# A change to a kernel

A Trainium2 kernel in raw Bass. Each change is traced through the code before it is run; then its result is given, and at the end why.

## The inputs

From the reference program:

~~~python
D_MODEL = 1024
BATCH = 1
SEQ = 256
DEPTH = 2
CHUNK = 64
D_MIX = D_MODEL
D_LRU = D_MIX // 2
LRU_BLOCKS = 8
LRU_BLOCK = D_LRU // LRU_BLOCKS
CONV_WIDTH = 4
LRU_C = 8.0
D_ATTN = D_MIX - D_LRU
HEAD_DIM = 64
N_Q_HEADS = D_ATTN // HEAD_DIM
N_KV_HEADS = 2
Q_PER_KV = N_Q_HEADS // N_KV_HEADS
D_KV = N_KV_HEADS * HEAD_DIM
WINDOW = 128
WINDOW_CHUNKS = WINDOW // CHUNK
BAND = WINDOW_CHUNKS * CHUNK
ROT_DIM = HEAD_DIM // 4
ROPE_THETA = 500000.0
MASK_VALUE = -1e30
OFF_GATE = D_LRU
OFF_Q = 2 * D_LRU
OFF_K = OFF_Q + D_ATTN
OFF_V = OFF_K + D_KV
D_IN = OFF_V + D_KV
D_FF = 2816
N_EXPERTS = 8
TOP_K = 2
D_FF_EXPERT = 2816
MOE_BLOCK = 256
N_DENSE = (DEPTH + 1) // 2
N_MOE = DEPTH // 2
DEEPNORM_ALPHA = (2 * DEPTH) ** 0.25
DEEPNORM_BETA = (8 * DEPTH) ** -0.25
LN_EPS = 1e-5
kernel_name = 'hybrid_rglru_swa_moe_deepnorm'
F32 = jnp.float32
~~~

The reference program's inputs, by name, type and shape:

~~~text
x: float32 [1, 256, 1024]
ln1_g: float32 [2, 1024]
ln1_b: float32 [2, 1024]
w_in: float32 [2, 1024, 1792]
conv_w: float32 [2, 4, 512]
conv_b: float32 [2, 512]
lru_wa: float32 [2, 8, 64, 64]
lru_ba: float32 [2, 512]
lru_wx: float32 [2, 8, 64, 64]
lru_bx: float32 [2, 512]
lru_lambda: float32 [2, 512]
attn_sink: float32 [2, 8]
w_out: float32 [2, 1024, 1024]
ln2_g: float32 [2, 1024]
ln2_b: float32 [2, 1024]
ffn_w_gate: float32 [1, 1024, 2816]
ffn_w_up: float32 [1, 1024, 2816]
ffn_w_down: float32 [1, 2816, 1024]
router_w: float32 [1, 1024, 8]
router_b: float32 [1, 8]
exp_w_gate: float32 [1, 8, 1024, 2816]
exp_w_up: float32 [1, 8, 1024, 2816]
exp_w_down: float32 [1, 8, 2816, 1024]
~~~

## The kernel

This version passes the check below. Parts that the changes do not touch are left out, as marked.

~~~python
from contextlib import ExitStack
import numpy as np
import concourse.bass as bass
from concourse import mybir
F32 = mybir.dt.float32
F32R = mybir.dt.float32r
I32 = mybir.dt.int32
U32 = mybir.dt.uint32
ALU = mybir.AluOpType
ACT = mybir.ActivationFunctionType
AX = mybir.AxisListType.X
P = 128
T = 256
NT = T // P
D = 1024
KT = D // P
DEPTH = 2
# ... lines 18 to 20 left out
HD = 64
# ... lines 22 to 27 left out
NCH = F // FC
NE = 8
ALPHA = float((2 * DEPTH) ** 0.25)
EPS = 1e-5
BIG = 1.0e6
PW = 2048
# ... lines 34 to 36 left out
SLOTS = RAW + 1
SEQ = [*range(RING, RAW), *range(RING), RAW]
SPLIT = 3
HW = PW // 2
MIXP = 11
FFP = 3 * NCH
STREAM = 2 * MIXP + FFP
# ... lines 44 to 58 left out
GATHER_AFTER = {17: 0, 20: 1}
# ... lines 60 to 78 left out
FIRST_GATHER_AFTER = {25: 0, 28: 1}
NTAB = NJ + EXTRA + 1
def piece_of(m):
    J, i = divmod(m, FFP)
    return CLASSES[J], J // 2, i
def home(J, i):
    if isinstance(J, int):
        r, at = divmod(J * FFP + i, SLOTS)
# ... lines 87 to 90 left out
    return s, J * (16 * FFP // RING) + 16 * (STREAM // RING + loads - NJ * FFP // RING + i // RING + 1)
def place(p):
    if p < STREAM:
        return p % RING, 16 * (p // RING + 1)
    return home(0, p - STREAM)
# ... lines 96 to 101 stand in the diff
    def __init__(self, eng, sem):
        self.eng, self.sem, self.base, self.k = eng, sem, 0, 0
    def link(self, ins):
        self.mark(ins)
        self.settle()
    def mark(self, ins):
        self.k += 1
        ins.then_inc(self.sem, 1)
    def settle(self):
        self.eng.wait_ge(self.sem, self.base + self.k)
def build(nc, W, x_d, par_d, wbd_d, gb_d, cst_d, rt_d, out_d):
    with ExitStack() as ctx:
        def sb(name, shape, dt=F32):
            return ctx.enter_context(nc.sbuf_tensor(name, shape, dt))
        def sem(name):
            return ctx.enter_context(nc.semaphore(name))
        raw, low = [], []
        for s in range(RAW):
            with nc.sbuf_tensor(f"raw{s}", [P, PW], F32) as raw_piece:
                raw.append(raw_piece)
            low.append(sb(f"low{s}", [P, PW], F32R))
        whi = sb("whi", [P, SPLIT, PW], F32R)
        with nc.sbuf_tensor("x", [P, NT, D], F32) as x:
            pass
        xl = sb("xl", [P, NT, D], F32R)
        with nc.sbuf_tensor("ah", [P, KT * T], F32R) as ah:
            pass
        xgh = sb("xgh", [P, KT, P], F32R)
        xg = sb("xg", [P, KT, 2 * NARROW])
        with nc.sbuf_tensor("al", [P, KT * T], F32R) as al:
            pass
        xgl = sb("xgl", [P, KT, P], F32R)
# ... lines 134 to 137 left out
        ident = sb("ident", [P, P])
# ... lines 139 to 141 left out
        sm = sb("sm", [P, 5, 16])
        bnst = sb("bnst", [P, NT, 2, 6])
        mv = sb("mv", [P, NT, 2])
        rstd = sb("rstd", [P, NT])
        eps = sb("eps", [P, 1])
        extra_i = sb("extra_i", [P, 1], I32)
        jobs_i = sb("jobs_i", [P, NTAB], I32)
# ... lines 149 to 156 stand in the diff
        yh = sb("yh", [P, D], F32R)
        with nc.sbuf_tensor("yl", [P, D], F32R) as yl:
            pass
        xr = sb("xr", [P, D])
        with nc.sbuf_tensor("xT", [P, KT, T], F32) as xT:
            pass
        xh = sb("xh", [P, NT, D], F32R)
        tabs = sb("tabs", [P, 688])
        acc = sb("acc", [P, NT, D])
        with nc.sbuf_tensor("spare", [P, PW], F32) as spare:
# ... lines 167 to 171 left out
        def region(first, n, pat=None, **kw):
# ... lines 173 to 185 left out
        gb = region(6160, 2048, pat="p (a n) -> p a n", a=2)
# ... lines 187 to 192 left out
        hs = region(0, NT * FC, pat="p (t n) -> p t n", t=NT)
        tri = rtab[:, 0:P]
# ... lines 195 to 201 stand in the diff
        lg = small(0, 16, "p (t e) -> p t e", t=NT)
        mx8 = small(16, 16, "p (t e) -> p t e", t=NT)
# ... lines 204 to 216 left out
        def tab(first, n=NE):
# ... lines 218 to 222 left out
        off, part, ej = (tab(80 + 20 * i, NTAB) for i in range(3))
# ... lines 224 to 230 left out
        bank = ctx.enter_context(nc.psum_tensor("bank", [P, 8, 512], F32))
# ... lines 232 to 235 left out
        def low_of(p):
            return low_slot(place(p)[0])
# ... lines 238 to 242 left out
        used = sem("piece_used")
# ... lines 244 to 247 left out
        wbd_in = sem("wbd_in")
        gb_in = sem("gb_in")
# ... lines 250 to 255 stand in the diff
        u_sb = sem("u_sb")
        uc_rdy = sem("uc_rdy")
# ... lines 258 to 271 left out
        yl_rdy = sem("yl_rdy")
        s_ps = sem("s_ps")
# ... lines 274 to 280 stand in the diff
        hTh0_rdy = sem("hTh_rdy_last_chunk_tile0")
        hTl0_rdy = sem("hTl_rdy_last_chunk_tile0")
        eps_rdy = sem("eps_rdy")
        xTa_rdy = sem("xTa_rdy")
        xTb_rdy = sem("xTb_rdy")
        yh_sb = sem("yh_sb")
        acc0_rdy = sem("acc0_rdy")
# ... lines 288 to 297 left out
        var_rdy = sem("var_rdy")
        std_rdy = sem("std_rdy")
# ... lines 300 to 328 left out
        xgh_rdy = sem("xgh_rdy")
        xgl_rdy = sem("xgl_rdy")
# ... lines 331 to 341 left out
        def xbank(t, g):
            return 6 * t + g
        @block.sync
        def _(sp):
# ... lines 346 to 352 left out
            with sp.Fori(1, rounds) as r:
                for s in range(RING):
                    sp.wait_ge(used, r * (2 * RING) + 2 * (s + 1 - RING))
                    sp.dma_start(raw[s][:, :], W[bass.ds(r * RING + s, 1)].rearrange("a p n -> (a p) n")
                                 ).then_inc(raw_in[s], 16)
            for m in range(NJ * FFP):
                s = SEQ[m % SLOTS]
                if FREE <= m < RAW:
                    sp.wait_ge(used, 2 * (STREAM + m - RAW + 1))
                elif m == RAW:
                    sp.wait_ge(o_ps, 2 * DEPTH)
                elif m >= SLOTS:
                    kind, n, i = piece_of(m - SLOTS)
                    if kind == "W":
                        sp.wait_ge(used, 2 * (STREAM + n * FFP + i + 1))
# ... lines 368 to 398 left out
        def _(pool):
# ... lines 400 to 402 left out
            def low(p):
                for h in range(2):
                    pool.wait_ge(hi_rdy, 2 * p + h + 1)
                    nc.gpsimd.tensor_tensor(low_of(p)[:, h * HW:(h + 1) * HW], piece_slot(place(p)[0])[:, h * HW:(h + 1) * HW],
                                            whi[:, p % SPLIT, h * HW:(h + 1) * HW].bitcast(F32),
                                            ALU.subtract).then_inc(pool_lo, 1)
# ... lines 409 to 484 left out
            for l in range(DEPTH):
                if l:
                    pool.wait_ge(x_rdy, 4 * l * NT)
                pool.dma_start(scr[:, 0:1024], wbd_d[l]).then_inc(wbd_in, 16)
                if l == DEPTH - 1:
                    pool.wait_ge(ylru_rdy, 2 * DEPTH)
                    pool.dma_start(rtab[:], rt_d).then_inc(rt_in, 16)
                pool.wait_ge(pt_ps, 4 * (l + 1))
# ... lines 493 to 498 stand in the diff
                    low(POOL_PIECES[1])
                else:
                    job_tables()
                    pool.wait_ge(freed, LAST_SPARE + (NJ // 2 - 1) * FFP + 1)
                    pool.dma_start(gbx.rearrange("p a n -> p (a n)"), gb_d[3]).then_inc(gb_in, 16)
                    pool.wait_ge(gb_in, 16 * 4)
# ... lines 505 to 509 left out
        def _(pe):
            def piece(p, h=1):
                if p in POOL_PIECES:
                    pe.wait_ge(pool_lo, 2 * POOL_PIECES.index(p) + h + 1)
                else:
                    pe.wait_ge(lo_rdy, 2 * p + h + 1)
            def transpose_x(ph, t, groups=(0, 1)):
                for g in groups:
                    if ph == 0:
                        pe.wait_ge(x_in[t], 16)
                        pe.wait_ge(ident_in, 16)
                    else:
                        pe.wait_ge(x_rdy, 2 * (NT * (ph - 1) + t) + g + 1)
                    for k in range(4):
# ... lines 524 to 529 stand in the diff
                    nc.tensor.matmul(bank[:, b, :], src[:, 0:P], src, start=True, stop=True)
            def split_ready(ph, t, g):
                pe.wait_ge(xTl_rdy, 4 * ph + 2 * t + g + 1)
            def three(out, sh, sl, mh, ml, first, last):
                nc.tensor.matmul(out, sh, mh, start=first, stop=False, skip_group_check=True)
                nc.tensor.matmul(out, sh, ml, start=False, stop=False, skip_group_check=True)
                return nc.tensor.matmul(out, sl, mh, start=False, stop=last, skip_group_check=True)
            def mixer(l):
# ... lines 538 to 542 left out
                def channels(p, b):
                    piece(p)
                    wh, wl = wslot(p)
                    for c in range(2):
                        for k in range(KT):
                            last = three(bank[:, b, c * T:(c + 1) * T], wh[:, k, c * P:(c + 1) * P],
                                         wl[:, k, c * P:(c + 1) * P], xTh[:, k, :], xTl[:, k, :], k == 0, k == KT - 1)
                            if c and k % 4 == 3:
                                last.then_inc(used, 1)
                def queries(half, t, ks=range(4)):
                    p = p0 + half
                    for k in ks:
# ... lines 555 to 559 left out
                        if t == NT - 1 and k % 2:
                            last.then_inc(used, 1)
                def rows(p, b, t):
                    wh, wl = wslot(p)
                    for k in range(KT):
# ... lines 565 to 568 left out
                        if t == NT - 1 and k % 4 == 3:
                            last.then_inc(used, 1)
                def gates(cp):
                    pe.wait_ge(wbd_in, 16 * (l + 1))
                    pe.wait_ge(uc_rdy, CT * l + 2 * cp + 2)
                    for g in range(2):
                        b = cp if g == 0 else 7 - cp
                        for c in range(2):
                            last = nc.tensor.matmul(bank[:, b, c * T:(c + 1) * T], wbd[:, g, 2 * cp + c, :],
                                                    uc[:, 2 * cp + c, :], start=True, stop=True)
                        last.then_inc(gate_ps, 1)
                if l == 0:
                    pe.wait_ge(warm_rdy, 1)
# ... lines 582 to 589 stand in the diff
                    queries(0, 0, range(2, 4))
                    queries(0, 1)
# ... lines 592 to 604 left out
                def heads(j):
                    return lambda t, k: (xTh[:, 2 * j + k, t * P:(t + 1) * P], xTl[:, 2 * j + k, t * P:(t + 1) * P])
# ... lines 607 to 656 left out
                def second(k, t, ns=(0, 1)):
                    piece(p0 + 8, k)
                    last = downmm((p0 + 8) % SPLIT, low_of(p0 + 8), k, heads(1)(t, k), False, False, t, ns)
                    if t == NT - 1 and 1 in ns:
                        last.then_inc(used, 1)
# ... lines 662 to 687 left out
                second(1, 1, (1,))
                for t in range(NT):
# ... lines 690 to 696 stand in the diff
                    last = downmm(p % SPLIT, low_of(p), k, act_t(t, k), first and k == 0, last_piece and k == 1, t)
# ... lines 698 to 704 stand in the diff
                wl = wlow[:, k * HW:(k + 1) * HW]
                for n in ns:
                    nc.tensor.matmul(bank[:, 2 + 2 * t + n, :], sh, wh[:, n * 512:(n + 1) * 512], start=st, stop=False,
                                     skip_group_check=True)
                for n in ns:
                    nc.tensor.matmul(bank[:, 2 + 2 * t + n, :], sh, wl[:, n * 512:(n + 1) * 512], start=False,
                                     stop=False, skip_group_check=True)
                for n in ns:
                    last = nc.tensor.matmul(bank[:, 2 + 2 * t + n, :], sl, wh[:, n * 512:(n + 1) * 512], start=False,
                                            stop=en, skip_group_check=True)
                return last
            def gate_up(slot, wlow, half, k, th, tl, t, b):
                wh = whi[:, slot, k * 512:(k + 1) * 512]
                wl = wlow[:, k * 512:(k + 1) * 512]
# ... lines 719 to 724 stand in the diff
                        last = nc.tensor.transpose(bank[:, 6 + t, k * P:(k + 1) * P], src(t, k), ident[:])
                last.then_inc(hT_ps, 1)
            def dense():
                def gate_up_tile(i, half, t):
                    for k in range(4):
# ... lines 730 to 739 left out
                        if t == NT - 1 and k % 2:
                            last.then_inc(used, 1)
# ... lines 742 to 753 left out
                for i, (kind, c) in enumerate(FFORDER[:T_MID]):
                    if i < 2:
                        continue
                    for t in range(NT):
                        if kind == "D":
                            if t == 0:
                                pe.wait_ge(hTl_rdy, c + 1)
                                if c == 0:
# ... lines 762 to 768 stand in the diff
                            gate_up_tile(i, "AB".index(kind), t)
                    if i in T_AFTER:
                        turn_h(T_AFTER[i])
                def part(c):
                    hh, hl = hbuf[c % 2]
                    return lambda t, k: (hh[:, t, k * P:(k + 1) * P], hl[:, t, k * P:(k + 1) * P])
                def half(p, k, c, t):
                    piece(p, k)
                    last = downmm(p % SPLIT, low_of(p), k, part(c)(t, k), False, c == NCH - 1 and k == 1, t)
                    if t == NT - 1:
                        last.then_inc(used, 1)
                def turn_last(t):
                    pe.wait_ge(h_rdy, NT * (NCH - 1) + t + 1)
                    for k in range(2):
                        last = nc.tensor.transpose(bank[:, 6 + t, k * P:(k + 1) * P], hs[:, t, k * P:(k + 1) * P],
                                                   ident[:])
# ... lines 785 to 787 left out
                turn_last(0)
                half(p, 0, NCH - 2, 0)
# ... lines 790 to 800 stand in the diff
                    for t in range(NT):
                        last = nc.tensor.matmul(bank[:, 4 + b, k * P:(k + 1) * P], x[:, t, kk * P:(kk + 1) * P],
# ... lines 803 to 824 left out
            def scatter_narrow(t):
                for n in range(2):
                    r = slice(n * NARROW, (n + 1) * NARROW)
                    nc.tensor.matmul(bank[:, 4 + n, :], ST[r, t, :], yh[r, 0:512], start=True, stop=False,
                                     skip_group_check=True)
                for n in range(2):
                    r = slice(n * NARROW, (n + 1) * NARROW)
                    nc.tensor.matmul(bank[:, 4 + n, :], ST[r, t, :], yl[r, 0:512], start=False, stop=True,
                                     skip_group_check=True).then_inc(sc_ps, 1)
            def narrow_piece(kind, c, slot, h, at):
                w = piece_slot(slot)
                for k in (2 * h, 2 * h + 1):
                    if kind == "D":
                        n = k % 2
                        last = nc.tensor.matmul(bank[n * NARROW:(n + 1) * NARROW, 2, :],
# ... lines 840 to 842 left out
                                                skip_group_check=True)
# ... lines 844 to 846 left out
                    for n in range(2):
                        last = nc.tensor.matmul(
                            bank[n * NARROW:(n + 1) * NARROW, c % 2, 0:FC].rearrange("p (a n) -> p a n", a=2),
                            xg[:, kk, at:at + NARROW], gu[:, :, n * P:(n + 1) * P], start=kk == 0, stop=kk == KT - 1,
                            skip_group_check=True)
                return last
            def between(i, J, wide, wide_before, first):
# ... lines 854 to 875 left out
                halves = FIRST_GATHER_AFTER if first else GATHER_AFTER
# ... lines 877 to 884 left out
            def wide_job(J, n, first):
# ... lines 886 to 888 left out
                for i, (kind, c) in enumerate(FFORDER):
                    slot = (STREAM + n * FFP + i) % SPLIT
                    wl = low_slot(home(J, i)[0])
                    for h in range(2):
                        pe.wait_ge(lo_rdy, 2 * (STREAM + n * FFP + i) + h + 1)
                        if kind == "D":
                            if h == 0:
                                if c == 0:
                                    if first:
                                        pe.wait_ge(cnt_rdy, 1)
                                    else:
                                        pe.wait_ge(yl_sb, J)
                                pe.wait_ge(hTl_rdy, NCH + n * NCH + c + 1)
# ... lines 902 to 907 stand in the diff
                                last = gate_up(slot, wl, "AB".index(kind), k, xgh, xgl, 0, c % 2)
                        last.then_inc(used, 1)
# ... lines 910 to 914 left out
            def narrow_job(J, n, wide_before, event, at):
# ... lines 916 to 926 left out
                for i, (kind, c) in enumerate(FFORDER):
                    slot, there = home(J, i)
                    pe.wait_ge(raw_in[slot], there)
# ... lines 930 to 943 left out
                    between(i, J, False, wide_before, False)
# ... lines 945 to 965 stand in the diff
                pe.wait_ge(mk_rdy, 1)
# ... lines 967 to 974 left out
            mixer(1)
# ... lines 976 to 981 stand in the diff
                    extra = pe.value_load(extra_i[0:1, 0:1], min_val=0, max_val=EXTRA)
# ... lines 983 to 1001 left out
        def _(act):
            act.dma_start(ident[:], cst_d[:, 0:P]).then_inc(ident_in, 16)
            def hi_half(p, h):
# ... lines 1005 to 1008 left out
                if p >= SPLIT:
                    act.wait_ge(used, 2 * (p - SPLIT) + h + 1)
# ... lines 1011 to 1015 left out
            def split_x(ph, t, groups=(0, 1)):
                for g in groups:
                    act.wait_ge(xT_ps, 4 * ph + 2 * t + g + 1)
# ... lines 1019 to 1021 left out
            def std(ph, then_hi):
                for t in range(NT):
                    act.wait_ge(var_rdy, NT * ph + t + 1)
                    if ph == 0:
                        act.wait_ge(eps_rdy, 1)
                    nc.scalar.activation(rstd[:, t:t + 1], mv[:, t, 1:2], ACT.Sqrt, bias=eps[:, 0:1]).then_inc(std_rdy, 1)
                    if t == 0 and then_hi:
# ... lines 1029 to 1040 stand in the diff
                    split_x(0, 0, (0,))
                    hi_half(0, 0)
# ... lines 1043 to 1047 left out
                    nc.scalar.activation(nsp[:, 2], nsp[:, 1], ACT.Exp, scale=-1.0).then_inc(nsp_e, 1)
                hi(p0 + 2)
                def rows_out(j, b, o):
                    act.wait_ge(used, 2 * (p0 + j + 1))
# ... lines 1052 to 1065 left out
                act.wait_ge(used, 2 * (p0 + 2))
# ... lines 1067 to 1069 left out
                for j in range(2):
                    act.wait_ge(used, 2 * (p0 + j + 3))
# ... lines 1072 to 1079 left out
                for g in range(2):
                    for c in (2 * g, 2 * g + 1):
                        nc.scalar.activation(avec[:, c, :], ri[:, 0, c, :], ACT.Exp, scale=nsp[:, 0, l, c:c + 1])
                    for c in (2 * g, 2 * g + 1):
                        last = nc.scalar.activation(tmp[:, c, :], ri[:, 0, c, :], ACT.Tanh,
                                                    scale=nsp[:, 1, l, c:c + 1])
                    last.then_inc(at_rdy, 1)
                nc.scalar.activation(junk[:, 7 + l:8 + l], ident[:, 0:1], ACT.Sqrt)
                def gelu(j):
                    act.wait_ge(used, 2 * (p0 + 6 + j))
# ... lines 1090 to 1108 left out
                for b in range(4):
                    act.wait_ge(s_max, 5 * l + b + 1)
                    for r in range(4):
                        n = 4 * b + r
                        last = nc.scalar.activation(pr[:, b, r, :], bank[:, SB[b], r * P:(r + 1) * P], ACT.Exp,
                                                    bias=sm[:, 1, n:n + 1], scale=0.125, accum_out=sm[:, 2, n:n + 1])
# ... lines 1115 to 1132 left out
            def dense():
# ... lines 1134 to 1144 left out
                for i in range(FFP):
# ... lines 1146 to 1148 left out
                    if i in H_AT:
# ... lines 1150 to 1152 left out
                        for t in range(0 if c else 1, NT):
                            if c == NCH - 1 and t == 0:
                                act.wait_ge(gu0_ps, 2)
                            else:
                                act.wait_ge(used, 2 * (MIXP + STEP[("B", c)] + 1))
# ... lines 1158 to 1160 left out
                    if i < NT:
                        act.wait_ge(x_rdy, 2 * (i + 1))
                        for n in range(2):
                            nc.scalar.activation(bank[:, 2 + 2 * i + n, :], x[:, i, n * 512:(n + 1) * 512], ACT.Copy,
                                                 scale=ALPHA).then_inc(seed_rdy, 1)
# ... lines 1166 to 1172 left out
                    if i == T_MID:
                        nc.scalar.activation(junk[:, 1:2], ident[:, 0:1], ACT.Sqrt)
# ... lines 1175 to 1177 left out
            mixer(1)
            nc.scalar.activation(junk[:, 6:7], ident[:, 0:1], ACT.Exp)
# ... lines 1180 to 1185 stand in the diff
                    if event is None:
                        act.wait_ge(xg0_ps, b + 1)
                    else:
                        act.wait_ge(xg_ps, 2 * event + b + 1)
                    nc.scalar.activation(xgh[:, 4 * b:4 * b + 4], bank[:, 4 + b, :].rearrange("p (k s) -> p k s", k=4),
                                         ACT.Copy).then_inc(xgh_rdy, 1)
# ... lines 1192 to 1202 left out
            def expert_split(J, n, i, h):
# ... lines 1204 to 1206 left out
                act.wait_ge(used, 2 * (q - SPLIT) + h + 1)
# ... lines 1208 to 1218 left out
            def wide_job(J, n, first):
# ... lines 1220 to 1222 left out
                def silu(c):
                    act.wait_ge(used, 2 * (STREAM + n * FFP + STEP[("B", c)] + 1))
# ... lines 1225 to 1249 left out
            def narrow_job(J, n, wide_before, next_wide, event):
# ... lines 1251 to 1259 left out
                for i in range(FFP):
                    if i == 0:
                        if wide_before:
                            act.wait_ge(used, 2 * (STREAM + (n + 1) * FFP))
# ... lines 1264 to 1296 left out
            for t in range(NT):
                act.wait_ge(mean_last, t + 1)
                nc.scalar.activation(dump.rearrange("p (b n) -> p b n", b=2), bank[:, LB[2 * t]:LB[2 * t] + 2, :],
                                     ACT.Square, bias=mv[:, t, 0:1], accum_out=mv[:, t, 1:2]).then_inc(ss_last, 1)
                act.wait_ge(ss_last, t + 1)
                nc.scalar.activation(rstd[:, t:t + 1], mv[:, t, 1:2], ACT.Sqrt, bias=eps[:, 0:1],
                                     scale=1.0 / D).then_inc(std_rdy, 1)
            act.wait_ge(rs_rdy, 1)
            for n in range(2):
                act.wait_ge(xc_rdy, n + 1)
                nc.scalar.activation(acc[:, 0, n * 512:(n + 1) * 512], bank[:, LB[n], :], ACT.Copy,
                                     scale=rstd[:, 0:1]).then_inc(xs_rdy, 1)
# ... lines 1309 to 1312 left out
        def _(dve):
            chain = Steps(dve, dve_step)
            link = chain.link
            V = nc.vector
            def lo_half(p, h):
                after_pool = h == 0 and p - 1 in POOL_PIECES
                if after_pool:
                    dve.wait_ge(pool_lo, 2 * POOL_PIECES.index(p - 1) + 2)
                dve.wait_ge(hi_rdy, 2 * p + h + 1)
                V.tensor_tensor(low_of(p)[:, h * HW:(h + 1) * HW], piece_slot(place(p)[0])[:, h * HW:(h + 1) * HW],
                                whi[:, p % SPLIT, h * HW:(h + 1) * HW].bitcast(F32),
                                ALU.subtract).then_inc(lo_rdy, 3 if after_pool else 1)
            def lo(p):
                for h in range(2):
                    lo_half(p, h)
            def split_x(ph, t, groups=(0, 1)):
                for g in groups:
                    dve.wait_ge(xTh_rdy, 4 * ph + 2 * t + g + 1)
                    V.tensor_tensor(xTl[:, 4 * g:4 * g + 4, t * P:(t + 1) * P],
# ... lines 1332 to 1354 stand in the diff
                def scale(t):
                    dve.wait_ge(var_rdy, NT * ph + t + 1)
                    dve.wait_ge(gb_in, 16 * (ph + 1))
                    for y, at in halves(t):
                        chain.mark(V.scalar_tensor_tensor(y, y, mv[:, t, 0:1], gb[:, 0, at], ALU.subtract, ALU.mult))
                    dve.wait_ge(std_rdy, NT * ph + t + 1)
                    link(V.reciprocal(rstd[:, t:t + 1], rstd[:, t:t + 1]))
# ... lines 1362 to 1367 stand in the diff
                if ph == 0:
# ... lines 1369 to 1381 stand in the diff
                link(V.tensor_scalar(nsp[:, 0], lam, -1.0, None, ALU.mult))
                V.tensor_tensor(nsp[:, 1], nsp[:, 0], lam, ALU.max).then_inc(nsp_rdy, 1)
# ... lines 1384 to 1398 left out
            def mixer(l):
# ... lines 1400 to 1408 left out
                dve.wait_ge(dve_step, chain.base + chain.k)
# ... lines 1410 to 1424 left out
                for j in range(2):
                    dve.wait_ge(u_sb, 2 * l + j + 1)
                    for tap in range(TAPS):
                        for c in (2 * j, 2 * j + 1):
                            w = pl[:, tap * CT + c:tap * CT + c + 1]
                            src = up[:, c, 1 + tap:1 + tap + T]
                            if tap == 0:
                                V.tensor_scalar(uc[:, c, :], src, w, pl[:, TAPS * CT + c:TAPS * CT + c + 1],
                                                ALU.mult, ALU.add).then_inc(chain.sem, 1)
                                chain.k += 1
                            else:
                                dve.wait_ge(chain.sem, chain.base + chain.k - 1)
                                ins = V.scalar_tensor_tensor(uc[:, c, :], src, w, uc[:, c, :], ALU.mult, ALU.add)
                                if tap == TAPS - 1:
                                    ins.then_inc(uc_rdy, 1)
                                    if c % 2 == 0:
                                        dve.wait_ge(chain.sem, chain.base + chain.k)
                                else:
                                    ins.then_inc(chain.sem, 1)
# ... lines 1444 to 1448 left out
                heads = qkv[:, :, 0:10 * HD].rearrange("p t (h d) -> p t h d", h=10)
# ... lines 1450 to 1496 left out
                dve.wait_ge(used, 2 * (p0 + 7))
# ... lines 1498 to 1530 left out
                for g in range(2):
                    lo_half(p0 + 9, g)
                    dve.wait_ge(yh_rdy, 3 * l + 2 + g)
                    V.tensor_tensor(xTl[:, 4 + 2 * g:6 + 2 * g, :], bank[:, g, :].rearrange("p (r t) -> p r t", r=2),
                                    xTh[:, 4 + 2 * g:6 + 2 * g, :].bitcast(F32), ALU.subtract).then_inc(yl_rdy, 1)
                lo(p0 + 10)
                dve.wait_ge(used, 2 * (p0 + 9))
# ... lines 1538 to 1541 left out
            def dense():
                def low_h(c):
                    dve.wait_ge(hTh_rdy, c + 1)
                    hh, hl = hbuf[c % 2]
                    V.tensor_tensor(hl, bank[:, 6:8, 0:FC], hh.bitcast(F32), ALU.subtract).then_inc(hTl_rdy, 1)
                def low_last(t):
# ... lines 1548 to 1552 left out
                    V.tensor_tensor(hl[:, t, :], bank[:, 6 + t, 0:FC], hh[:, t, :].bitcast(F32),
                                    ALU.subtract).then_inc(hTl_rdy if t else hTl0_rdy, 1)
                for i in range(FFP):
# ... lines 1556 to 1565 left out
                    lo_half(MIXP + i + 2, 0)
                    if i == T_MID:
                        low_last(1)
                    lo_half(MIXP + i + 2, 1)
                norm(1, MIXP + FFP)
# ... lines 1571 to 1577 stand in the diff
                                 rb.unsqueeze(1).broadcast_to([P, NT, NE]), ALU.add))
            for t in range(NT):
                chain.mark(V.max(mx8[:, t, :], lg[:, t, :]))
            chain.settle()
            for t in range(NT):
                chain.mark(V.max_index(ix8[:, t, :].bitcast(U32), mx8[:, t, :], lg[:, t, :]))
            chain.settle()
            V.tensor_tensor(tw[:, 0, :], mx8[:, :, 1], mx8[:, :, 0], ALU.subtract).then_inc(tw_in, 1)
# ... lines 1586 to 1594 left out
            def tables():
# ... lines 1596 to 1601 left out
                for t in range(NT):
                    link(V.tensor_scalar(wt_e[:, t], oh[:, 0, t, :], tw[:, 2, t:t + 1], None, ALU.mult))
                    ins = V.scalar_tensor_tensor(wt_e[:, t], oh[:, 1, t, :], tw[:, 3, t:t + 1], wt_e[:, t],
# ... lines 1605 to 1613 left out
                        ins = V.tensor_scalar(S[:, t, n:2 * n], iota[:, 0:n], more[t], None, ALU.is_equal)
                ins.then_inc(S_rdy, 1)
# ... lines 1616 to 1623 stand in the diff
            def add_up(count, t, n, b, w):
                dve.wait_ge(sc_ps, count)
                sl = acc[:, t, n * 512:(n + 1) * 512]
                V.scalar_tensor_tensor(sl, bank[:, b, :], w, sl, ALU.mult, ALU.add).then_inc(acc_rdy, 1)
            def expert_split(n, i, h):
# ... lines 1629 to 1632 left out
                V.tensor_tensor(low_slot(s)[:, h * HW:(h + 1) * HW], piece_slot(s)[:, h * HW:(h + 1) * HW],
                                whi[:, q % SPLIT, h * HW:(h + 1) * HW].bitcast(F32), ALU.subtract).then_inc(lo_rdy, 1)
            def y_low(J, wide_before):
                dve.wait_ge(yh_sb, J)
                if wide_before:
                    V.tensor_tensor(yl[:], bank[:, 2:4, :].rearrange("p b n -> p (b n)"), yh[:].bitcast(F32),
                                    ALU.subtract).then_inc(yl_sb, 1)
                else:
                    V.tensor_tensor(yl[:, 0:512], bank[:, 2, :], yh[:, 0:512].bitcast(F32),
                                    ALU.subtract).then_inc(yl_sb, 1)
            def wide_job(J, n, first):
# ... lines 1644 to 1646 left out
                def low_h(c):
                    dve.wait_ge(hTh_rdy, NCH + n * NCH + c + 1)
                    V.tensor_tensor(htl[:, c % 2, :], bank[:, 6, 0:FC], hth[:, c % 2, :].bitcast(F32),
                                    ALU.subtract).then_inc(hTl_rdy, 1)
# ... lines 1651 to 1696 left out
                        for h in range(2):
                            expert_split(n + 1, i, h)
# ... lines 1699 to 1706 stand in the diff
                    dve.wait_ge(tab_rdy, 3)
                if CLASSES[J] == "W":
# ... lines 1709 to 1723 left out
            chain.sem, chain.base, chain.k = dve_tail, 0, 0
# ... lines 1725 to 1736 left out
            dve.wait_ge(gb_in, 16 * 4)
            dve.wait_ge(mean_last, NT)
            for t in range(NT):
                dve.wait_ge(std_rdy, NT * 3 + t + 1)
                V.reciprocal(rstd[:, t:t + 1], rstd[:, t:t + 1]).then_inc(rs_rdy, 1)
                for n in range(2):
                    y = bank[:, LB[2 * t + n], :]
                    ins = V.scalar_tensor_tensor(y, y, mv[:, t, 0:1], gbx[:, 0, n * 512:(n + 1) * 512],
# ... lines 1745 to 1751 left out
            for n in range(2):
                V.scalar_tensor_tensor(acc[:, 1, n * 512:(n + 1) * 512], bank[:, LB[2 + n], :], rstd[:, 1:2],
                                       gbx[:, 1, n * 512:(n + 1) * 512], ALU.mult, ALU.add).then_inc(x_rdy, 1)
def pack_weights(v):
    W = np.empty((NPIECE, P, PW), np.float32)
    at = 0
# ... lines 1758 to 1790 left out
def kernel(**inputs):
# ... lines 1792 to 1809 left out
    gb = np.empty((2 * DEPTH, P, 2, D), np.float32)
    for l in range(DEPTH):
        for a in range(2):
            gb[2 * l + a, :, 0] = v[f"ln{a + 1}_g"][l]
            gb[2 * l + a, :, 1] = v[f"ln{a + 1}_b"][l]
    cst = np.zeros((P, P + 64), np.float32)
    cst[:, 0:P] = np.eye(P)
    inv = (500000.0 ** (-np.arange(0, ROT, 2, dtype=np.float32) / np.float32(ROT))).astype(np.float32)
    ang = (np.arange(T, dtype=np.float32)[:, None] * inv[None, :]).reshape(NT, P, ROT // 2)
# ... lines 1819 to 1830 stand in the diff
    arrays = {k: np.ascontiguousarray(a) for k, a in arrays.items()}
    aps = [nc.dram_tensor(k, a.shape, F32, kind="ExternalInput").ap() for k, a in arrays.items()]
    out = nc.dram_tensor("out_d", (NT, P, D), F32, kind="ExternalOutput").ap()
    build(nc, *aps, out)
    r = run(nc, [arrays], core_ids=[0])
    return r.results[0]["out_d"].reshape(1, T, D)
~~~

## The check

Each version is built for the chip and then run in the instruction-level simulator with its race detector on. The run must end, and the outputs must be finite and agree with the reference within bounds. A version can fail by a data race, a semaphore race, a deadlock, NaN or inf, wrong values, a read of memory that it has not written, or a refusal by the build. The simulator fills memory that was never written with NaN and refuses most reads of bytes that still belong to an earlier tile.

## Change 1, to the kernel above

~~~diff
--- before.py
+++ after.py
@@ -96,6 +96,7 @@
 WARM = {"start": 8, "x1": 5, "mixer": 0, "dense": 0, "last_mixer": 0, "tile": 4, "tile2": 2, "split": 3, "rank": 7,
         "slots": 3}
 POOL_PIECES = (MIXP + 1, MIXP + FFP + 1)
+RTW = 3 * P + KT * NE + NE + 2 * KT
 CHANW = TAPS * CT + 4 * CT
 PARW = CHANW + 2 * NH
 class Steps:
@@ -149,8 +150,8 @@
         junk = sb("junk", [P, 11])
         with nc.sbuf_tensor("scr", [P, 10384], F32) as scr:
             pass
-        rtab = sb("rtab", [P, 3 * P + KT * NE + NE])
-        msc = sb("msc", [P, 272])
+        rtab = sb("rtab", [P, RTW])
+        msc = sb("msc", [P, 256])
         S = sb("S", [P, NT, P], F32R)
         ST = sb("ST", [P, NT, P], F32R)
         he = sb("he", [P, FC])
@@ -195,7 +196,9 @@
         ones = rtab[:, P:2 * P]
         iota = rtab[:, 2 * P:3 * P]
         rw = rtab[:, 3 * P:3 * P + KT * NE]
-        rb = rtab[:, 3 * P + KT * NE:]
+        rb = rtab[:, 3 * P + KT * NE:3 * P + KT * NE + NE]
+        gainT = rtab[:, RTW - 2 * KT:RTW - KT]
+        shiftT = rtab[:, RTW - KT:RTW]
         def small(first, n, pat=None, **kw):
             r = msc[:, first:first + n]
             return r.rearrange(pat, **kw) if pat else r
@@ -250,6 +253,7 @@
         rt_in = sem("rt_in")
         warm_rdy = sem("warm_rdy")
         x_rdy = sem("x_rdy")
+        x1_step = sem("x1_times_gain")
         xT_ps = sem("xT_ps")
         xTh_rdy = sem("xTh_rdy")
         xTl_rdy = sem("xTl_rdy")
@@ -274,7 +278,10 @@
         s_max = sem("s_max")
         s_exp = sem("s_exp")
         es_rdy = sem("es_rdy")
-        y0_ps = sem("y0_ps")
+        y_ps = sem("y_ps_tile_half")
+        z_rdy = sem("centred_scaled_half0_rdy")
+        z1_rdy = sem("centred_scaled_half1_rdy")
+        nm_rdy = sem("minus_mean_over_std_rdy")
         seed_rdy = sem("seed_rdy")
         res_rdy = sem("res_rdy")
         hT0_ps = sem("hT_ps_last_chunk_tile0")
@@ -493,6 +500,14 @@
                 pool.dma_start(gb.rearrange("p a n -> p (a n)"), gb_d[2 * l]).then_inc(gb_in, 16)
                 if l == 0:
                     low(POOL_PIECES[0])
+                if l == DEPTH - 1:
+                    pool.wait_ge(gb_in, 16 * 3)
+                    for n in range(2):
+                        h = slice(n * 512, (n + 1) * 512)
+                        pool.wait_ge(xT_ps, 12 + 2 + n + 1)
+                        nc.gpsimd.tensor_tensor(x[:, 1, h], x[:, 1, h], gb[:, 0, h], ALU.mult).then_inc(x1_step, 1)
+                        pool.wait_ge(x1_step, n + 1)
+                        nc.gpsimd.tensor_tensor(x[:, 1, h], x[:, 1, h], gb[:, 1, h], ALU.add).then_inc(x_rdy, 1)
                 pool.wait_ge(x_rdy, 2 * NT * (2 * l + 1))
                 if l == 0:
                     pool.dma_start(gb.rearrange("p a n -> p (a n)"), gb_d[1]).then_inc(gb_in, 16)
@@ -524,6 +539,12 @@
                         last = nc.tensor.transpose(bank[:, xbank(t, g), k * P:(k + 1) * P],
                                                    x[:, t, (4 * g + k) * P:(4 * g + k + 1) * P], ident[:])
                     last.then_inc(xT_ps, 1)
+            def transpose_z(g):
+                pe.wait_ge(z1_rdy if g else z_rdy, 1)
+                for k in range(4):
+                    last = nc.tensor.transpose(bank[:, xbank(1, g), k * P:(k + 1) * P],
+                                               x[:, 1, (4 * g + k) * P:(4 * g + k + 1) * P], ident[:])
+                last.then_inc(xT_ps, 1)
             quiet = htl[:, :, :].rearrange("p t n -> p (t n)")
             def keep_warm(n, b, src=ah[:, 4 * T:4 * T + 512]):
                 for _ in range(n):
@@ -582,8 +603,8 @@
                     keep_warm(WARM["start"], 6, quiet)
                 else:
                     keep_warm(WARM["dense"], 6)
-                transpose_x(2 * l, 0)
                 if l == 0:
+                    transpose_x(0, 0)
                     keep_warm(WARM["x1"], 5, quiet)
                     queries(0, 0, range(2))
                     transpose_x(0, 1)
@@ -690,7 +711,10 @@
                     pe.wait_ge(res_rdy, 4 * l + 2 * t + 2)
                     for j in range(2, 4):
                         pe.wait_ge(yl_rdy, 4 * l + j + 1)
-                        down(p0 + 7 + j, heads(j), False, j == 3, t)
+                        if j == 3 and l == DEPTH - 1:
+                            down_last(p0 + 10, heads(j), t, 2 * l)
+                        else:
+                            down(p0 + 7 + j, heads(j), False, j == 3, t)
             def down(p, act_t, first, last_piece, t):
                 for k in range(2):
                     piece(p, k)
@@ -698,7 +722,19 @@
                     if t == NT - 1:
                         last.then_inc(used, 1)
                 if last_piece and t == 0:
-                    last.then_inc(y0_ps, 1)
+                    last.then_inc(y_ps, 1)
+            def down_last(p, act_t, t, ph):
+                order = [(0, 0), (0, 1), (1, 0), (1, 1)] if t or ph == 1 else [(0, 0), (1, 0), (0, 1), (1, 1)]
+                for n, k in order:
+                    if n == 0:
+                        piece(p, k)
+                    last = downmm(p % SPLIT, low_of(p), k, act_t(t, k), False, k == 1, t, (n,))
+                    if t == NT - 1 and n == 1:
+                        last.then_inc(used, 1)
+                    elif k == 1:
+                        last.then_inc(y_ps, 1)
+                    if t == NT - 1 and (n, k) in ((0, 1), (1, 0)):
+                        transpose_x(ph + 1, 0, (n,))
             def downmm(slot, wlow, k, parts, st, en, t, ns=(0, 1)):
                 sh, sl = parts
                 wh = whi[:, slot, k * HW:(k + 1) * HW]
@@ -719,6 +755,18 @@
                 kk = 4 * half + k
                 return three(bank[:, b, :], th[:, kk, t * P:(t + 1) * P], tl[:, kk, t * P:(t + 1) * P],
                              wh, wl, kk == 0, kk == KT - 1)
+            def first_products(slot, wlow):
+                wh = [whi[:, slot, k * 512:(k + 1) * 512] for k in range(2)]
+                pe.wait_ge(xgh_rdy, 1)
+                for k in range(2):
+                    nc.tensor.matmul(bank[:, 0, :], xgh[:, k, :], wh[k], start=k == 0, stop=False, skip_group_check=True)
+                    nc.tensor.matmul(bank[:, 0, :], xgh[:, k, :], wlow[:, k * 512:(k + 1) * 512], start=False, stop=False,
+                                     skip_group_check=True)
+                pe.wait_ge(xgl_rdy, 1)
+                for k in range(2):
+                    last = nc.tensor.matmul(bank[:, 0, :], xgl[:, k, :], wh[k], start=False, stop=False,
+                                            skip_group_check=True)
+                return last
             def transpose_h(src, nt):
                 for t in range(nt):
                     for k in range(2):
@@ -762,7 +810,7 @@
                                     pe.wait_ge(seed_rdy, 2 * NT)
                             hh, hl = hbuf[c % 2]
                             down(MIXP + i, lambda t, k: (hh[:, t, k * P:(k + 1) * P], hl[:, t, k * P:(k + 1) * P]),
-                                 False, c == NCH - 1, t)
+                                 False, False, t)
                         else:
                             if kind == "A":
                                 pe.wait_ge(h_rdy, NT * (c - 1) + t + 1)
@@ -790,11 +838,11 @@
                 turn_last(1)
                 half(p, 1, NCH - 2, 0)
                 pe.wait_ge(hTl0_rdy, 1)
-                down(p + 1, part(NCH - 1), False, True, 0)
+                down_last(p + 1, part(NCH - 1), 0, 1)
                 half(p, 0, NCH - 2, 1)
                 half(p, 1, NCH - 2, 1)
                 pe.wait_ge(hTl_rdy, NCH)
-                down(p + 1, part(NCH - 1), False, True, 1)
+                down_last(p + 1, part(NCH - 1), 1, 1)
             def gather_first(b):
                 for k in range(4):
                     kk = 4 * b + k
@@ -902,6 +950,10 @@
                             last = downmm(slot, wl, h, (hth[:, c % 2, h * P:(h + 1) * P], htl[:, c % 2, h * P:(h + 1) * P]),
                                           c == 0 and h == 0, c == NCH - 1 and h == 1, 0)
                         else:
+                            if first and i == 0 and h == 0:
+                                last = first_products(slot, wl)
+                                last.then_inc(used, 1)
+                                continue
                             if c == 0 and h == 0:
                                 pe.wait_ge(xgl_rdy, 2 * n + "AB".index(kind) + 1)
                             for k in (2 * h, 2 * h + 1):
@@ -945,21 +997,21 @@
             def router():
                 def logits(t):
                     for g in range(2):
-                        if t == 1 and g == 1:
-                            pe.wait_ge(xTb_rdy, 1)
-                        else:
-                            pe.wait_ge(xTa_rdy, 2 * t + g + 1)
+                        if t == 0:
+                            pe.wait_ge(xTa_rdy, g + 1)
                         for k in range(4 * g, 4 * g + 4):
+                            if t:
+                                pe.wait_ge(xTb_rdy if g else xTa_rdy, k % 4 + 1 + 2 * (1 - g))
                             last = nc.tensor.matmul(bank[:, 3, (3 + t) * NE:(4 + t) * NE], xT[:, k, t * P:(t + 1) * P],
                                                     rw[:, k * NE:(k + 1) * NE], start=k == 0, stop=k == KT - 1)
                     last.then_inc(lg_ps, 1)
                 keep_warm(WARM["last_mixer"], 6)
-                transpose_x(3, 0)
                 pe.wait_ge(rt_in, 16)
                 keep_warm(WARM["tile"], 3, quiet)
                 logits(0)
                 keep_warm(WARM["tile2"], 6, quiet)
-                transpose_x(3, 1)
+                transpose_z(0)
+                transpose_z(1)
                 keep_warm(WARM["split"], 4, quiet)
                 logits(1)
                 keep_warm(WARM["rank"], 4)
@@ -976,6 +1028,7 @@
             router()
             pe.wait_ge(S_rdy, 1)
             for b in range(2):
+                pe.wait_ge(x_rdy, 2 * NT * (2 * DEPTH - 1) - 1 + b)
                 gather_first(b)
             for J in range(NJ):
                 if J == NJ - 2:
@@ -1029,12 +1082,21 @@
                         hi_half(then_hi, 1)
                     if ph < 2:
                         split_x(ph + 1, t)
-                    if ph == 2:
-                        for g in range(2 - t):
-                            act.wait_ge(xT_ps, 12 + 2 * t + g + 1)
-                            nc.scalar.activation(xT[:, 4 * g:4 * g + 4, t * P:(t + 1) * P],
-                                                 bank[:, xbank(t, g), :].rearrange("p (k t) -> p k t", k=4),
+                    if ph == 2 and t == 0:
+                        for g in range(2):
+                            act.wait_ge(xT_ps, 12 + g + 1)
+                            nc.scalar.activation(xT[:, 4 * g:4 * g + 4, 0:P],
+                                                 bank[:, xbank(0, g), :].rearrange("p (k t) -> p k t", k=4),
                                                  ACT.Copy).then_inc(xTa_rdy, 1)
+                    elif ph == 2:
+                        act.wait_ge(nm_rdy, 1)
+                        nc.scalar.activation(x[:, 1, 512:D], bank[:, 5, :], ACT.Identity, bias=mv[:, 0, 0:1],
+                                             scale=rstd[:, 1:2]).then_inc(z1_rdy, 1)
+                        act.wait_ge(rt_in, 16)
+                        act.wait_ge(xT_ps, 12 + 3)
+                        for k in range(4):
+                            nc.scalar.activation(xT[:, k, P:T], bank[:, xbank(1, 0), k * P:(k + 1) * P], ACT.Identity,
+                                                 bias=shiftT[:, k:k + 1], scale=gainT[:, k:k + 1]).then_inc(xTa_rdy, 1)
             def mixer(l):
                 p0 = l * (MIXP + FFP)
                 if l == 0:
@@ -1180,6 +1242,7 @@
             act.wait_ge(tw_in, 1)
             nc.scalar.activation(tw[:, 1, :], tw[:, 0, :], ACT.Exp).then_inc(tw_e, 1)
             for t in range(NT):
+                act.wait_ge(x_rdy, 2 * NT * (2 * DEPTH - 1))
                 nc.scalar.activation(acc[:, t, :], x[:, t, :], ACT.Copy, scale=ALPHA).then_inc(acc0_rdy, 1)
             def rows_wide(event):
                 for b in range(2):
@@ -1332,23 +1395,27 @@
                                     bank[:, xbank(t, g), :].rearrange("p (k t) -> p k t", k=4),
                                     xTh[:, 4 * g:4 * g + 4, t * P:(t + 1) * P].bitcast(F32),
                                     ALU.subtract).then_inc(xTl_rdy, 1)
-            def copy_x(t):
-                dve.wait_ge(xT_ps, 12 + 2 * t + 2)
-                V.tensor_copy(xT[:, 4:8, t * P:(t + 1) * P],
-                              bank[:, xbank(t, 1), :].rearrange("p (k t) -> p k t", k=4)).then_inc(xTb_rdy, 1)
+            def copy_z():
+                dve.wait_ge(rt_in, 16)
+                dve.wait_ge(xT_ps, 12 + 4)
+                for k in range(4, KT):
+                    V.tensor_scalar(xT[:, k, P:T], bank[:, xbank(1, 1), (k - 4) * P:(k - 3) * P], gainT[:, k:k + 1],
+                                    shiftT[:, k:k + 1], ALU.mult, ALU.add).then_inc(xTb_rdy, 1)
             def halves(t):
                 return [(bank[:, 2 + 2 * t + n, :], slice(n * 512, (n + 1) * 512)) for n in range(2)]
             def residual(t):
                 for y, at in halves(t):
                     V.scalar_tensor_tensor(y, x[:, t, at], ALPHA, y, ALU.mult, ALU.add).then_inc(res_rdy, 1)
             def norm(ph, last_piece):
-                def sums(t):
-                    if t == 0:
-                        dve.wait_ge(y0_ps, ph + 1)
-                    else:
-                        dve.wait_ge(used, 2 * last_piece)
-                    for n, (y, at) in enumerate(halves(t)):
-                        chain.mark(V.bn_stats(bnst[:, t, n, :], y))
+                def sums(t, ns=(0, 1)):
+                    for n in ns:
+                        if t == 0:
+                            dve.wait_ge(y_ps, 3 * ph + n - 1 if ph else 1)
+                        elif ph and n == 0:
+                            dve.wait_ge(y_ps, 3 * ph + 1)
+                        else:
+                            dve.wait_ge(used, 2 * last_piece)
+                        chain.mark(V.bn_stats(bnst[:, t, n, :], halves(t)[n][0]))
                 def stats(t):
                     chain.settle()
                     V.bn_aggr(mv[:, t, :], bnst[:, t].rearrange("p a b -> p (a b)")).then_inc(var_rdy, 1)
@@ -1362,6 +1429,15 @@
                     for y, at in halves(t):
                         V.scalar_tensor_tensor(x[:, t, at], y, rstd[:, t:t + 1], gb[:, 1, at],
                                                ALU.mult, ALU.add).then_inc(x_rdy, 1)
+                def centre_and_scale():
+                    dve.wait_ge(var_rdy, NT * ph + 2)
+                    dve.wait_ge(std_rdy, NT * ph + 2)
+                    link(V.reciprocal(rstd[:, 1:2], rstd[:, 1:2]))
+                    V.scalar_tensor_tensor(mv[:, 0, 0:1], mv[:, 1, 0:1], -1.0, rstd[:, 1:2], ALU.mult,
+                                           ALU.mult).then_inc(nm_rdy, 1)
+                    y, at = halves(1)[0]
+                    V.tensor_scalar(x[:, 1, at], y, mv[:, 1, 0:1], rstd[:, 1:2], ALU.subtract,
+                                    ALU.mult).then_inc(z_rdy, 1)
                 sums(0)
                 stats(0)
                 scale(0)
@@ -1369,13 +1445,17 @@
                     lo_half(last_piece, 1)
                 if ph < 2:
                     split_x(ph + 1, 0)
-                sums(1)
-                stats(1)
-                scale(1)
-                if ph < 2:
+                    sums(1)
+                    stats(1)
+                    scale(1)
                     split_x(ph + 1, 1)
                 else:
-                    copy_x(1)
+                    sums(1, (0,))
+                    lo_half(STREAM, 0)
+                    sums(1, (1,))
+                    stats(1)
+                    centre_and_scale()
+                    copy_z()
             def softplus():
                 dve.wait_ge(par_in, 16)
                 lam = par[:, :, TAPS * CT + 3 * CT:TAPS * CT + 4 * CT]
@@ -1571,7 +1651,6 @@
             mixer(0)
             dense()
             mixer(1)
-            lo_half(STREAM, 0)
             dve.wait_ge(lg_ps, NT)
             dve.wait_ge(rt_in, 16)
             link(V.tensor_tensor(lg[:], bank[:, 3, 3 * NE:5 * NE].rearrange("p (t e) -> p t e", t=NT),
@@ -1616,8 +1695,8 @@
             def low_x(t):
                 dve.wait_ge(xh_rdy, t + 1)
                 V.tensor_tensor(xl[:, t, :], x[:, t, :], xh[:, t, :].bitcast(F32), ALU.subtract).then_inc(xl_rdy, 1)
-            def rows_wide(J, n):
-                for b in range(2):
+            def rows_wide(J, n, halves_of_rows=(0, 1)):
+                for b in halves_of_rows:
                     dve.wait_ge(xgh_rdy, 2 * n + b + 1)
                     V.tensor_tensor(xgl[:, 4 * b:4 * b + 4], bank[:, 4 + b, :].rearrange("p (k s) -> p k s", k=4),
                                     xgh[:, 4 * b:4 * b + 4].bitcast(F32), ALU.subtract).then_inc(xgl_rdy, 1)
@@ -1699,8 +1778,10 @@
             one_hot([ps_e[:, t, FIRST:FIRST + 1] for t in range(NT)], WIDE)
             lo_half(STREAM, 1)
             tables()
-            rows_wide(0, 0)
-            lo(STREAM + 1)
+            rows_wide(0, 0, (0,))
+            lo_half(STREAM + 1, 0)
+            rows_wide(0, 0, (1,))
+            lo_half(STREAM + 1, 1)
             dve.wait_ge(acc0_rdy, NT)
             for J in range(NJ):
                 if J == 1:
@@ -1819,12 +1900,14 @@
     tab = cst[:, P:].reshape(P, NT, 2, 2, ROT // 2)
     for a, fn in enumerate((np.cos, np.sin)):
         tab[:, :, a] = fn(ang).transpose(1, 0, 2)[:, :, None, :]
-    rt = np.zeros((P, 3 * P + KT * NE + NE), np.float32)
+    rt = np.zeros((P, RTW), np.float32)
     rt[:, 0:P] = np.triu(np.ones((P, P)), 1)
     rt[:, P:2 * P] = 1.0
     rt[:, 2 * P:3 * P] = np.arange(P)
     rt[:, 3 * P:3 * P + KT * NE] = v["router_w"][0].reshape(KT, P, NE).transpose(1, 0, 2).reshape(P, KT * NE)
-    rt[:, 3 * P + KT * NE:] = v["router_b"][0]
+    rt[:, 3 * P + KT * NE:RTW - 2 * KT] = v["router_b"][0]
+    rt[:, RTW - 2 * KT:RTW - KT] = v["ln1_g"][1].reshape(KT, P).T
+    rt[:, RTW - KT:] = v["ln1_b"][1].reshape(KT, P).T
     nc = bacc.Bacc("TRN2", target_bir_lowering=False, num_devices=1, dynamic_dma_scratch_size=1024)
     arrays = {"W": W, "x_d": x, "par_d": par, "wbd_d": wbd.reshape(DEPTH, P, 1024),
               "gb_d": gb.reshape(2 * DEPTH, P, 2 * D), "cst_d": cst, "rt_d": rt}
~~~

### Trace

1. Diff, in order.
- Constants, `rtab`, `msc`: `RTW` = 384+64+8+16 = 472. `rtab` gains 16 words, `msc` drops from 272 to 256. `gainT` is 456:464, `shiftT` 464:472, `rb` 448:456.
- Semaphores: `x1_step`, `y_ps` (for `y0_ps`), `z_rdy`, `z1_rdy`, `nm_rdy`.
- Pool: finishes `x[:, 1]` with gain and shift in two halves, raising `x_rdy`.
- PE: `transpose_z` (banks 6, 7); the tile-0 transpose moves from `mixer(1)` and `router` into `down_last` (banks 0, 1); `first_products` (bank 0); per-k logits waits; gather waits on `x_rdy`.
- ACT: half 1 of z, `xT` with shift and gain, a wait before `acc`.
- DVE: `copy_z`, split `sums`, `centre_and_scale`, `lo_half(STREAM, 0)` moved, row halves interleaved with `lo_half(STREAM + 1, ...)`.
- Host: `rt` widened.

2. Does the table agree on both sides? The host fills 448:456 with `router_b`, then `v["ln1_g"][1].reshape(KT, P).T`, shape [128, 8], where (p, k) is feature 128k+p. This is partition p of transposed block k. Phase 2 is the norm after layer 1's mixer, and its gb is `gb_d[2]` = ln1 of layer 1. Same parameters. Space changes by +16-16 words, nothing. The printed `msc` views end by 120+NTAB; other `small` and `tab` lines are left out.

3. Count `y_ps`. Phase 0: `down(..., True, 0)` gives 1, and `sums` waits 1. Dense, t=0: (0,1) gives 2, (1,1) gives 3; waits are 3+n-1 = 2, 3. t=1: (0,1) gives 4, wait 3+1 = 4; (1,0) and (1,1) raise `used`. Phase 2: t=0 gives 5, 6 against 6+n-1 = 5, 6; t=1 gives 7 against 7. The dense loop now passes False, so it adds none. One engine raises it, in order.

4. Count `used` and protect the piece slots. At t=1 the order is (0,0), (0,1), (1,0), (1,1). Weight half 0 was last read at (1,0), half 1 at (1,1), exactly where the two increments sit. `piece(p, k)` is reached for both k under n==0 before any n==1 use of that k. Start flags are False and stop falls on k=1, so each bank 2+2t+n gets the same products.

5. Can the embedded transpose deadlock? After (0,1), `transpose_x(ph + 1, 0, (0,))` waits `x_rdy` 4ph+1: 5 for dense, 9 for the mixer. DVE raises it in `scale(0)`, which needs `y_ps` from t=0 and `std_rdy`, issued by ACT before `hi_half(then_hi, 1)`. If that hi half waits for the last piece's `used`, PE still reaches (1,1), since PE needs only `x_rdy`. No cycle.

6. Banks 0 and 1 at that moment. In the mixer their last printed reader is DVE's `bank[:, g, :]` with `yl_rdy`; PE has waited 4l+4, and ACT's `yh_rdy` precedes it. In dense, `turn_last(1)` waited `h_rdy` for the last chunk; the exact readers are left out. DVE meanwhile reads banks 2, 3 and 4 while PE writes 5, 0 or 1: separate banks.

7. ACT can now write `xTh` tile 0 before dense's last matmuls end. Do those matmuls read it? They read `hbuf`, while `gate_up_tile` needs the `xTh` data throughout dense, during which `hbuf` is filled; the two cannot share bytes. In phase 2 ACT writes `xT`, sharing the printed allocation with `xh`, not with the heads.

8. `lo_half(STREAM, 0)` now stands before `stats(1)`. If ACT made that hi half only after `std(2, ...)`, ACT would wait for `var_rdy` 6 and DVE for `hi_rdy`. ACT's call is left out. Its own slot wait is `used` 2(STREAM-3)+1, piece p0+8, met before the norm. Phase 0's `lo_half(last_piece, 1)` inside the norm beside `hi_half(then_hi, 1)` suggests half 0 is made before `std`. Nothing printed contradicts it, so no deadlock can be established, though this is a real uncertainty. `lo_rdy` order stays p0+10, then STREAM.

9. z itself. `bn_aggr` raises `var_rdy` to 6; DVE waits it and `std_rdy` 6, takes the reciprocal with `link`, then writes `mv[:, 0, 0:1]` = -mean·rstd. Tile 0's mean had its last reads in `scale(0)`, settled by that `link`. ACT waits `nm_rdy` 1 and computes rstd·y + bias from bank 5; DVE does (y-mean)·rstd from bank 4. Both halves equal z. DVE's statistics read of bank 5 was settled before `bn_aggr`. VectorE's DRAIN does not make a same-engine read-after-write safe, as the Trainium skill states under "The DRAIN you can't avoid", and each dependent pair here has a wait.

10. `x[:, 1]` writers. DVE and ACT overwrite it after the residual reads, ordered through `res_rdy`, PE, and `used` or `y_ps`. PE's `transpose_z(0)` gives `xT_ps` 15, `transpose_z(1)` 16; Pool waits 12+2+n+1 = 15, 16, so it never overwrites data still being transposed. Between mult and add Pool waits `x1_step` 1, then 2. It touches SBUF only, as GpSimd must. `gb` is covered by `gb_in` 48.

11. Is `x_rdy` a semaphore race with two incrementers? DVE's 9 and 10 precede PE's transposes in `down_last`, which precede 15, hence Pool's 11 and 12. Gather b waits 12-1+b = 11, 12, matching half b; ACT's `acc` copy waits 12. DVE's next printed increments are at the tail. Whether a left-out DVE temporary overlays `gb` while Pool reads it cannot be seen.

12. Transposed evacuation. ACT reads bank 6 after 15, DVE bank 7 after 16. `xTa_rdy` is 2 from tile 0, then 3..6; logits wait k+1+2 = 3..6. `xTb_rdy` 1..4 matches k%4+1. Both wait `rt_in`. `keep_warm` on bank 4 follows `z_rdy`; bank 3 follows `x_rdy` 10; gathering into bank 5 follows `z1_rdy`.

13. `first_products`: half 0 of piece STREAM holds k=0,1; bank 0 starts at k=0, and every other product adds. `xgh_rdy` 1 and `xgl_rdy` 1 cover k 0..3, so h=1 (k=2,3) is also covered. The `continue` follows its own `used` increment; lines 910-914 are left out. Bank 0's earlier tile-0 transpose was read before `logits(0)`, by `xTa_rdy`.

14. DVE row 0, `lo_half(STREAM+1, 0)`, row 1: ACT's second `xgh` copy depends on `gather_first(1)`, issued before the job. Of the `used` counts, ACT's hi of STREAM+1 needs only old ones. No cycle whichever ACT does first.

15. Weighing: counts, banks and algebra close. The riskiest new access is Pool rewriting `x[:, 1, h]` that PE transposes, closed by `pool.wait_ge(xT_ps, 12 + 2 + n + 1)`. The residual doubt is the unseen ACT position of hi(STREAM), which would be a deadlock. A pass is forecast.

Verdict before the run: it passes the check (chance of passing: 80 in 100).

### Result

The version passed the check. It also gave the right result on a Trainium2 chip.

## Why change 1 passed

A near version failed with a data race:

~~~text
RaceCondition: Single-core race (core 0)
WRITE(acc) without proper synchronization with prior op READ(scr) which is Pool instruction #18, but this WRITE is only synchronized with Pool instructions through #14.
Prior Instruction I-2547 :  PL TensorTensor wait:S[xT_ps]>=15 out=[dt.float32@x_set+1024:[[2048, 128], [1, 512]]] in=[dt.float32@x_set+1024:[[2048, 128], [1, 512]], dt.float32@scr_set+6160:[[10384, 128], [1, 512]]] op=AluOpType.mult  update:S[x1_times_gain]++1
[cut]
~~~

From that version to this one:

~~~diff
--- before.py
+++ after.py
@@ -1243,5 +1243,5 @@
             nc.scalar.activation(tw[:, 1, :], tw[:, 0, :], ACT.Exp).then_inc(tw_e, 1)
             for t in range(NT):
-                act.wait_ge(x_rdy, 2 * (NT * 2 + t + 1))
+                act.wait_ge(x_rdy, 2 * NT * (2 * DEPTH - 1))
                 nc.scalar.activation(acc[:, t, :], x[:, t, :], ACT.Copy, scale=ALPHA).then_inc(acc0_rdy, 1)
             def rows_wide(event):
~~~

The most fragile new access is Pool's late read of `gb`, not only its write of `x[:, 1]`. `scr` is released at `pass`, so later tensors reuse its bytes. If `rtab` starts where `scr` did, the words run 472 + 256 + 256 + 256 + 256 (`he`) + 1024 (`yh`) + 1024 (`xr`, over `yl`) + 2048 (`xh`, over `xT`) + 688 (`tabs`) = 6280, where `acc` starts. `gb` spans 6160 to 8208. `FC` = 256 is inferred from the two 128-column blocks.

`act.wait_ge(x_rdy, 2 * NT * (2 * DEPTH - 1))` waits for 12: ten from DVE, then Pool's two. Each Pool add follows its mult through `x1_step`, so 12 means all four `gb` reads are finished before either tile of `acc` is written.

The near version waited `2 * (NT * 2 + t + 1)`, 10 for tile 0 and 12 for tile 1. Ten needs none of Pool's mults and adds on `x[:, 1]`, and `tw_in` does not depend on them either. The message names the Pool mult reading `scr_set+6160`, 512 words, and a WRITE to `acc`. The two versions differ only in the wait before the tile 0 copy (10 against 12; tile 1 waits 12 in both), so the write is that copy. By the sum above it starts at word 6280, inside that read. The rule comes from the code's allocation and the message: a write over reused bytes must be ordered after every earlier reader.

The trace in hindsight. Step 11 decided it: it read that the `acc` copy waits 12, but took it as a matter of `x[:, 1]` and counts. It left open whether "a left-out DVE temporary overlays `gb`"; the tensor over `gb` was the printed `acc`, written by ACT. Step 15 likewise named the rewrite of `x[:, 1, h]` as the riskiest access and missed this one. The counts recheck: `y_ps` 1, 2 to 4, 5 to 7; `x_rdy` 9 to 12; `xTa_rdy` 3 to 6.

Step 2's "120+NTAB" assumed that `tab` indexes `msc`, whose body is left out. Steps 6, 8, 13 and 14 leaned partly on left-out lines. The pass settles step 8's doubt: there is no deadlock over hi(STREAM).

To carry over. When a change makes an engine read a shared region later, add up the allocations that reuse those bytes and check that each later writer waits for that engine's last read, even if the writer touches a tensor of another name.
